# A change to a kernel

A Trainium2 kernel in raw Bass. Each change is traced through the code before it is run; then its result is given, and at the end why.

## The inputs

From the reference program:

~~~python
D_MODEL = 1024
BATCH = 1
SEQ = 256
DEPTH = 2
D_PLE = 256
HEAD_DIM = 64
FOX_WIDTH = D_MODEL // 2
FOX_HEADS = FOX_WIDTH // HEAD_DIM
HGRN_WIDTH = D_MODEL // 2
HGRN_HEADS = HGRN_WIDTH // HEAD_DIM
HGRN_KEY_DIM = HEAD_DIM
HGRN_VAL_DIM = HEAD_DIM
D_MIX = FOX_WIDTH + HGRN_WIDTH
IN_SPLIT_SIZES = (FOX_WIDTH, FOX_WIDTH, FOX_WIDTH, FOX_HEADS, HGRN_WIDTH, HGRN_WIDTH, HGRN_WIDTH, HGRN_WIDTH)
D_IN = sum(IN_SPLIT_SIZES)
IN_SPLIT_IDX = tuple(int(v) for v in np.cumsum(IN_SPLIT_SIZES)[:-1])
Q_BLOCK = 128
CHUNK = 64
D_FF = 2816
N_EXPERTS = 8
TOP_K = 2
D_EXPERT = 3584
N_DENSE = (DEPTH + 1) // 2
N_MOE = DEPTH // 2
EPS = 1e-6
kernel_name = "hybrid_fox_hgrn2_moe_ple_trunk"
_drawn_inputs = setup_inputs
def setup_inputs(seed: int = 0) -> dict:
    key = jax.random.key(seed)
    ks = jax.random.split(key, 21)
    def nrm(k, shape, scale):
        return jax.random.normal(k, shape, jnp.float32) * scale
    def gain(k, shape):
        return 1.0 + nrm(k, shape, 0.02)
    return {
        'x': nrm(ks[0], (BATCH, SEQ, D_MODEL), 1.0),
        'p': nrm(ks[1], (DEPTH, BATCH, SEQ, D_PLE), 1.0),
        'w_in': nrm(ks[2], (DEPTH, D_MODEL, D_IN), D_MODEL ** -0.5),
        'fox_gate_bias': 2.0 + nrm(ks[3], (DEPTH, FOX_HEADS), 0.5),
        'fox_out_gain': gain(ks[4], (DEPTH, FOX_WIDTH)),
        'hgrn_lb_logits': nrm(ks[5], (DEPTH, HGRN_WIDTH), 0.1),
        'hgrn_out_gain': gain(ks[6], (DEPTH, HGRN_WIDTH)),
        'w_out': nrm(ks[7], (DEPTH, D_MIX, D_MODEL), D_MIX ** -0.5),
        'mix_norm_gain': gain(ks[8], (DEPTH, D_MODEL)),
        'ffn_norm_gain': gain(ks[9], (DEPTH, D_MODEL)),
        'ple_norm_gain': gain(ks[10], (DEPTH, D_MODEL)),
        'w_ffn_gate': nrm(ks[11], (N_DENSE, D_MODEL, D_FF), D_MODEL ** -0.5),
        'w_ffn_up': nrm(ks[12], (N_DENSE, D_MODEL, D_FF), D_MODEL ** -0.5),
        'w_ffn_down': nrm(ks[13], (N_DENSE, D_FF, D_MODEL), D_FF ** -0.5),
        'w_router': nrm(ks[14], (N_MOE, D_MODEL, N_EXPERTS), D_MODEL ** -0.5),
        'w_exp_gate': nrm(ks[15], (N_MOE, N_EXPERTS, D_MODEL, D_EXPERT), D_MODEL ** -0.5),
        'w_exp_up': nrm(ks[16], (N_MOE, N_EXPERTS, D_MODEL, D_EXPERT), D_MODEL ** -0.5),
        'w_exp_down': nrm(ks[17], (N_MOE, N_EXPERTS, D_EXPERT, D_MODEL), D_EXPERT ** -0.5),
        'w_ple': nrm(ks[18], (DEPTH, D_PLE, D_MODEL), D_PLE ** -0.5),
        'w_ple_gate': nrm(ks[19], (DEPTH, D_MODEL, D_MODEL), D_MODEL ** -0.5),
        'final_norm_gain': gain(ks[20], (D_MODEL,)),
    }
def setup_inputs(seed=0):
    import zlib
    import numpy as np
    out = dict(_drawn_inputs(seed))
    spreads = {}
    factors = {'hgrn_out_gain': 4.846,
     'ple_norm_gain': 40.115,
     'final_norm_gain': 25.621,
     'ffn_norm_gain': 2.877,
     'fox_out_gain': 2.723}
    for name, (base, spread) in spreads.items():
        noise = np.random.default_rng([zlib.crc32(name.encode()), seed]).standard_normal(out[name].shape)
        drawn = base * np.exp(spread * noise) if base else spread * noise
        out[name] = __import__('jax').numpy.asarray(drawn.astype(out[name].dtype))
    for name, factor in factors.items():
        out[name] = (out[name] * factor).astype(out[name].dtype)
    return out
~~~

## The kernel

This version passes the check below. Parts that the changes do not touch are left out, as marked.

~~~python
from contextlib import ExitStack
import concourse.bass as bass
from concourse import mybir
P = 128
DEPTH = 2
SEQ = 256
TT = SEQ // P
D = 1024
KT = D // P
DPLE = 256
PKT = DPLE // P
HD = 64
# ... lines 13 to 20 left out
HALF = KT // 2
CHUNK = HALF * NC
# ... lines 23 to 31 left out
LEVELS = [1, 2, 4, 8, 16, 32, 64]
# ... lines 33 to 41 left out
COL = dict(fq=0, fk=W, fv=2 * W, fg=3 * W, hq=3 * W + NH, hf=4 * W + NH, hi=5 * W + NH, hg=6 * W + NH)
IN_ORDER = ["hg", "hf", "hq", "fq", "fk", "hi", "fv"]
# ... lines 44 to 77 left out
STATIC = static_chunks()
# ... lines 79 to 83 left out
def split_before(turn):
    return 4 * turn - (4 if turn > TURN_NORM[MOE_NORM] else 0)
# ... lines 86 to 91 left out
def trunk(nc, x, p, w_in, fox_gate_bias, fox_out_gain, hgrn_lb_logits, hgrn_out_gain, w_out,
# ... lines 93 to 95 left out
    with ctx:
# ... lines 97 to 108 left out
        uTh = sb("uTh", [P, KT, SEQ], F32R)
        uTl = sb("uTl", [P, KT, SEQ], F32R)
# ... lines 111 to 121 left out
        before = sb("before", [P, P])
        ones = sb("ones", [P, SEQ])
# ... lines 124 to 183 left out
        uTeh, uTel = uTh[:, :, 0:P], uTl[:, :, 0:P]
# ... lines 185 to 188 left out
        def bank(b, *shape):
            if len(shape) == 2:
                return psum[b][:, 0:shape[0] * shape[1]].rearrange("p (a b) -> p a b", a=shape[0])
            return psum[b][:, :]
# ... lines 193 to 219 left out
        hi_a = sem("hi_a")
# ... lines 221 to 228 left out
        small_in = sem("small_in")
# ... lines 230 to 233 left out
        consts = sem("consts")
# ... lines 235 to 237 left out
        zeroed = sem("zeroed")
        vec_T = sem("vec_T")
        vec_ready = sem("vec_ready")
        dchain = sem("dchain")
# ... lines 242 to 248 left out
        uh_ready = sem("uh_ready")
        uT_ready = sem("uT_ready")
# ... lines 251 to 257 left out
        tile0_in = sems("tile0_in", DEPTH)
# ... lines 259 to 284 left out
        def source(key):
# ... lines 286 to 288 left out
            if kind == "in":
                return rows_of(w_in[l], hf * HALF, HALF, COL[c], NC)
            if kind == "out":
                return rows_of(w_out[l], hf * HALF, HALF, c * NC, NC)
            if kind in ("fg", "fu"):
# ... lines 294 to 296 left out
                return rows_of(w, hf * HALF, HALF, c * NC, NC)
# ... lines 298 to 301 left out
            return rows_of(w_ple_gate[l], hf * HALF, HALF, c * NC, NC)
# ... lines 303 to 310 left out
        def _(sp):
            for t in range(TT):
                sp.dma_start(h[:, t, :], x[0, t * P:(t + 1) * P, :]).then_inc(x_in[t], 16)
            for n, key in enumerate(STATIC):
                src = source(key)
                if n == RAW:
# ... lines 317 to 319 left out
                    with nc.allow_non_contiguous_dma(reason="a few gate biases, one per partition"):
                        for c0 in (0, HD):
                            sp.dma_start(bias[c0:c0 + NH, :], fox_gate_bias.rearrange("l h -> h l")).then_inc(small_in, 16)
                    sp.dma_start(wr[:, :, :], w_router[0].rearrange("(k p) e -> p k e", p=P)).then_inc(small_in, 16)
# ... lines 324 to 326 left out
            def expert(i, e):
                for n, (kind, r, hf) in enumerate(EXP_ORDER):
# ... lines 329 to 332 left out
                    else:
                        w = w_exp_gate if kind == "g" else w_exp_up
                        src = w[0, bass.ds(e, 1), hf * HALF * P:(hf + 1) * HALF * P, r * NC:(r + 1) * NC]
                    s = (NSTATIC + n) % RAW
                    sp.dma_start(as_k(raw[:, s, :], 2 if kind == "d" else HALF),
# ... lines 338 to 357 left out
        def _(pool):
# ... lines 359 to 366 left out
            for t in (masks, before, pick):
                v = t[:, :, :] if len(t.shape) == 3 else t[:, :]
                nc.gpsimd.memset(v, 0.0).then_inc(zeroed, 1)
            nc.gpsimd.memset(causal[:, :], 0.0).then_inc(zeroed, 1)
            nc.gpsimd.memset(ones[:, :], 1.0).then_inc(zeroed, 1)
            nc.gpsimd.memset(scores[:, :, :, :], 0.0).then_inc(zeroed, 1)
            nc.gpsimd.iota(iota[:, :], pattern=[[1, P]], base=0, channel_multiplier=0,
                           allow_small_or_imprecise_dtypes=True).then_inc(consts, 1)
# ... lines 375 to 379 left out
            pool.wait_ge(zeroed, ZEROED)
            nc.gpsimd.affine_select(out=causal[:, :], in_=causal[:, :], compare_op=ALU.is_ge, fill=NEG,
                                    base=0, pattern=[[-1, P]], channel_multiplier=1).then_inc(consts, 1)
            nc.gpsimd.affine_select(out=before[:, :], in_=before[:, :], compare_op=ALU.is_ge, fill=1.0,
                                    base=0, pattern=[[-1, P]], channel_multiplier=1).then_inc(consts, 1)
            nc.gpsimd.affine_select(out=pick[:, :, :], in_=pick[:, :, :], compare_op=ALU.not_equal, fill=1.0,
                                    base=0, pattern=[[-1, NH], [0, P]], channel_multiplier=1).then_inc(consts, 1)
            pool.wait_ge(consts, 4)
            nc.gpsimd.affine_select(out=pick[:, :, :], in_=pick[:, :, :], compare_op=ALU.not_equal, fill=1.0,
                                    base=-HD, pattern=[[-1, NH], [0, P]], channel_multiplier=1).then_inc(consts, 1)
            nc.gpsimd.affine_select(out=masks[:, NL - 1, :], in_=masks[:, NL - 1, :], compare_op=ALU.not_equal,
                                    fill=1.0, base=0, pattern=[[-1, P]], channel_multiplier=1).then_inc(consts, 1)
            built = 6
            for i, m in enumerate(LEVELS):
                nb = P // (2 * m)
                v = masks[:, i, :].rearrange("p (b u m) -> p b u m", u=2, m=m)[:, :, 1, :]
                nc.gpsimd.affine_select(out=v, in_=v, compare_op=ALU.is_ge, fill=1.0, base=-m,
                                        pattern=[[-2 * m, nb], [0, m]], channel_multiplier=1).then_inc(consts, 1)
                built += 1
                pool.wait_ge(consts, built)
                nc.gpsimd.affine_select(out=v, in_=v, compare_op=ALU.is_ge, fill=0.0, base=0,
                                        pattern=[[-2 * m, nb], [0, m]], channel_multiplier=1).then_inc(consts, 1)
                built += 1
            assert built == CONSTS
# ... lines 404 to 425 left out
        def _(act):
# ... lines 427 to 444 left out
            def hi_upto(m):
                while ahead[0] <= min(m, NSTATIC - 1):
                    n = ahead[0]
                    act.wait_ge(filled[n % RAW], 16 * fills(n))
                    if n >= SPLIT:
                        act.wait_ge(consumed, n - SPLIT + 1)
                    nc.scalar.activation(whi[:, n % SPLIT, :], raw[:, n % RAW, :], ACT.Copy).then_inc(hi_a, 1)
                    ahead[0] += 1
            def hi_parts(turn, t):
                for q in range(2):
                    act.wait_ge(tmp_ready, 4 * turn + 2 * t + q + 1)
                    s = slice(t * P, (t + 1) * P)
                    nc.scalar.activation(uTh[:, 4 * q:4 * q + 4, s], uT[:, 4 * q:4 * q + 4, s], ACT.Copy).then_inc(uh_ready, 1)
# ... lines 458 to 473 left out
            def head_root(l, j):
                c = slice(j * NH, (j + 1) * NH)
                act.wait_ge(hms[l], j + 1)
                nc.scalar.activation(hy[:, c], hm[:, c], ACT.Ln).then_inc(hln[l], 1)
                act.wait_ge(hln[l], j + 1)
                nc.scalar.activation(hy[:, c], hy[:, c], ACT.Exp, scale=-0.5).then_inc(hry[l], 1)
            def head_hi(l, j):
                half, t = 1 - j // 2, j % 2
                act.wait_ge(tmp_ready, 4 * TURN_MIX[l] + j + 1)
                s = (slice(None), slice(4 * half, 4 * half + 4), slice(t * P, (t + 1) * P))
                nc.scalar.activation(uTh[s], uT[s], ACT.Copy).then_inc(uh_ready, 1)
            def mixer(l):
                first = STATIC.index(("in", l, "hg", 0))
# ... lines 487 to 490 left out
                hi_upto(first + 3)
                out_of(hgate[:, 0, :], bank(0), ACT.Silu, 1.0, tile0_in[l], 1)
                out_of(hgate[:, 1, :], bank(1), ACT.Silu, 1.0, consumed, first + 2)
                nc.scalar.preload_act_table(ACT.Sigmoid)
                hi_upto(first + 4)
                for c in range(2):
                    b = bank((3 + c) % 4, 2, SEQ)
                    act.wait_ge(consumed, first + 3 + c)
                    nc.scalar.activation(fT[:, 2 * c:2 * c + 2, :], b, ACT.Sigmoid)
                    nc.scalar.activation(keyT[:, 2 * c:2 * c + 2, :], b, ACT.Sigmoid, scale=-1.0).then_inc(proj_a[l], 1)
                    hi_upto(first + 5 + c)
# ... lines 502 to 509 left out
                hi_upto(first + 8)
                for j, (to, scale) in enumerate(((hqT, 1.0), (qT, HD ** -0.5), (kT, 1.0))):
                    for c in range(2):
                        u = 5 + 2 * j + c
                        out_of(to[:, 2 * c:2 * c + 2, :], bank(u % 4, 2, SEQ), ACT.Copy, scale, consumed, first + u)
                        hi_upto(first + u + (4 if j == 0 and c == 0 else 5))
                for par in range(2):
                    act.wait_ge(lev[l], 2 * (STEPS - 1) + par + 1)
                    nc.scalar.activation(cross[:, par::2, :], bank(step_bank(STEPS - 1) + par, NP, P), ACT.Copy).then_inc(cross_ready[l], 1)
                hi_upto(first + 16)
                out_of(hv[:, 0, :], bank(3), ACT.Copy, 1.0, tile0_in[l], 2)
                unit_exp(l, 0)
                unit_exp(l, 1)
                out_of(hv[:, 1, :], bank(0), ACT.Copy, 1.0, consumed, first + 12)
                hi_upto(first + 17)
                pT_out(l, 0)
                pT_out(l, 1)
                unit_exp(l, 2)
                unit_exp(l, 3)
                head_square(l, 0, HGRN_BANK[0], hgrn_o[l], 1)
                head_root(l, 0)
                head_square(l, 1, HGRN_BANK[1], hgrn_o[l], 2)
                out_of(fv[:, 0, :], bank(1), ACT.Copy, 1.0, tile0_in[l], 3)
                pT_out(l, 2)
                pT_out(l, 3)
                head_root(l, 1)
                unit_exp(l, 4)
                unit_exp(l, 5)
                head_hi(l, 0)
                out_of(fv[:, 1, :], bank(2), ACT.Copy, 1.0, consumed, first + 14)
                pT_out(l, 4)
                pT_out(l, 5)
                head_hi(l, 1)
                head_square(l, 2, FOX_BANK[0], fox_o[l], 1)
# ... lines 544 to 552 stand in the diff
                nc.scalar.activation(pT[0][:, :, :], bank(P_BANK[l], PKT, SEQ), ACT.Copy).then_inc(pT_hi[l], 1)
            def gate(l, t, n, *ready):
                act.wait_ge(*ready)
                nc.scalar.activation(sig[:, t, n * NC:(n + 1) * NC], bank(4 + 2 * t + n), ACT.Sigmoid).then_inc(ple_sig[l], 1)
            def turn_hi(i, r):
                act.wait_ge(exT_ps, i * EXR + (r + 1))
                nc.scalar.activation(exhT[r % 2][0], bank(4, 4, P), ACT.Copy).then_inc(exT_hi, 1)
            act.wait_ge(eps_ready, 1)
            for t in range(TT):
                act.wait_ge(x_in[t], 16)
                norm(0, t)
            for t in range(TT):
                hi_upto(t)
                hi_parts(TURN_NORM[0], t)
            mixer(0)
            out0 = STATIC.index(("out", 0, *OUT_ORDER[0]))
            nc.scalar.preload_act_table(ACT.Sqrt)
            hi_upto(out0 + 5)
            act.wait_ge(h_ready[1], 2)
            norm(1, 0)
            hi_upto(out0 + 6)
            hi_parts(TURN_NORM[1], 0)
            hi_upto(out0 + 7)
            act.wait_ge(h_ready[1], 4)
            norm(1, 1)
            nc.scalar.preload_act_table(ACT.Silu)
            hi_upto(out0 + 8)
# ... lines 580 to 582 left out
            def silu(r):
                n = ff_halves(r) * NC // 2
                end = done(("fg", 0, r, ff_halves(r) - 1))
                hi_upto(end + 1)
# ... lines 587 to 591 left out
            def hidden_hi(r):
                nt = 2 * ff_halves(r)
                hi_upto(done(("fg", 0, r + 1, 0) if r + 1 < FFR else ("fu", 0, r, ff_halves(r) - 1)) + 1)
# ... lines 595 to 602 left out
            hi_upto(pe0 - 1)
# ... lines 604 to 607 left out
            hi_upto(pe0 + 1)
# ... lines 609 to 611 left out
            hi_upto(pe0 + 2)
# ... lines 613 to 616 left out
            hi_upto(pe0 + 4)
            hi_parts(TURN_NORM[2], 1)
            gate(0, 0, 0, first_gate[0], 1)
            hi_upto(pe0 + 5)
# ... lines 621 to 625 left out
            hi_upto(pe0 + 6)
# ... lines 627 to 634 left out
            def hi(n, i):
# ... lines 636 to 638 left out
                nc.scalar.activation(whi[:, s % SPLIT, :], raw[:, s % RAW, :], ACT.Copy).then_inc(hi_a, 1)
# ... lines 640 to 649 left out
            hi_upto(NSTATIC - 1)
# ... lines 651 to 706 left out
        def _(dve):
# ... lines 708 to 722 left out
            def lo_upto(m):
                while split_to[0] <= min(m, NSTATIC - 1):
                    dve.wait_ge(hi_a, split_to[0] + 1)
                    lo_part(split_to[0])
                    split_to[0] += 1
            def norm_root(k, t):
                c = slice(t, t + 1)
# ... lines 730 to 736 left out
            def norm(k, t):
                norm_root(k, t)
                normed(t)
            def normed(t):
                V.tensor_scalar(un[:, t, :], h[:, t, :], ry[:, t:t + 1], rt[:, t:t + 1], ALU.mult, ALU.mult).then_inc(un_ready, 1)
# ... lines 742 to 750 left out
            def gains(turn, t, row):
                gained(turn, t, row)
                gains_rest(turn, t)
            def gained(turn, t, row):
                for q in range(2):
                    dve.wait_ge(uT_psum, 4 * turn + 2 * t + q + 1)
# ... lines 757 to 759 left out
            def gains_rest(turn, t):
                for q in range(2):
                    s = (slice(None), slice(4 * q, 4 * q + 4), slice(t * P, (t + 1) * P))
                    dve.wait_ge(uh_ready, split_before(turn) + 2 * t + q + 1)
                    V.tensor_tensor(uTl[s], uT[s], uTh[s].bitcast(F32), ALU.subtract).then_inc(uT_ready, 1)
# ... lines 765 to 783 left out
            def choose(t):
                c = slice(t * NE, (t + 1) * NE)
# ... lines 786 to 789 left out
                link(V.tensor_copy(topf[:, c], topi[:, c]))
                V.tensor_scalar(oh1[:, c], iota[:, 0:NE], topf[:, t * NE:t * NE + 1], None, ALU.is_equal).then_inc(dchain, 1)
                chain[0] += 1
                link(V.tensor_scalar(oh2[:, c], iota[:, 0:NE], topf[:, t * NE + 1:t * NE + 2], None, ALU.is_equal))
            def add_to_h(t, n, of, ready):
                hv_ = h[:, t, n * NC:(n + 1) * NC]
                V.tensor_tensor(hv_, of, hv_, ALU.add).then_inc(ready, 1)
            def halves(v, m):
                f = v.rearrange("p a b -> p (a b)").rearrange("p (b u m) -> p b u m", u=2, m=m)
                return f[:, :, 1, :], f[:, :, 0, :]
            def lower_bounds():
                dve.wait_ge(lb_exp, 1)
                link(V.tensor_tensor(lbc, lbb[:, 0:NP], lbb[:, NP:2 * NP], ALU.add))
                link(V.reciprocal(lbc, lbc))
                link(V.memset(lb[:, 0, :], 0.0))
                link(V.tensor_tensor(lb[:, 1, :], lbb[:, NP:2 * NP], lbc, ALU.mult))
                link(V.tensor_scalar(oml[:, :, :], lb[:, :, :], -1.0, 1.0, ALU.mult, ALU.add))
            def mixer(l):
                first = STATIC.index(("in", l, "hg", 0))
                lo_upto(first + 5)
                dve.wait_ge(proj_a[l], 4)
                if l == 1:
                    for m in range(NP):
                        V.tensor_scalar(fT[:, m, :], fT[:, m, :], oml[:, l, m:m + 1], lb[:, l, m:m + 1], ALU.mult, ALU.add).then_inc(dchain, 1)
                        chain[0] += 1
                    for m in range(NP):
                        V.tensor_scalar(keyT[:, m, :], keyT[:, m, :], oml[:, l, m:m + 1], None, ALU.mult).then_inc(
# ... lines 817 to 822 stand in the diff
                if l == 0:
                    lower_bounds()
                lo_upto(first + 6)
                for m in LEVELS[:-1]:
                    pair = spans[m].rearrange("p (b u) -> p b u", u=2)
                    link(V.tensor_tensor(spans[2 * m], pair[:, :, 0], pair[:, :, 1], ALU.mult))
                dve.wait_ge(fg_ln[l], 1)
                link(V.scalar_tensor_tensor(small_fg[0], small_fg[0], 0.0, small_fg[1], ALU.min, ALU.subtract))
                link(V.tensor_tensor_scan(small_fg[1], ones[:, :], small_fg[0], 0.0, ALU.mult, ALU.add))
                V.tensor_scalar(negc[:, :], small_fg[1], -1.0, None, ALU.mult).then_inc(negc_ready[l], 1)
                def unit_max(u):
                    t, par, heads = UNITS[u]
                    dve.wait_ge(logits[l], u + 1)
                    n = NC // len(heads)
                    s3 = bank(SBANK[u], len(heads), n)
                    cm = causal[:, :].unsqueeze(1).to_broadcast([P, len(heads), P])
                    link(V.tensor_tensor(s3[:, :, n - P:n], s3[:, :, n - P:n], cm, ALU.add))
                    c0 = t * NH + heads[0]
                    V.tensor_reduce(nmax[:, c0:c0 + 2 * len(heads) - 1:2], s3, AX, ALU.max, negate=True).then_inc(nmax_ready[l], 1)
                def decay(i):
                    m = LEVELS[i]
                    dve.wait_ge(lev[l], 2 * (i + 3))
                    pair = spans[m].rearrange("p (b u) -> p b u", u=2)
                    nb = NP * SEQ // (2 * m)
                    later, earlier = (pair[:, :, k].unsqueeze(2).to_broadcast([P, nb, m]) for k in (1, 0))
                    (_, kl), (qu, _) = halves(keyT, m), halves(qP, m)
# ... lines 849 to 867 left out
                def mean_square(j):
                    c = slice(j * NH, (j + 1) * NH)
# ... lines 870 to 878 left out
                def head_norm(j):
                    half, t = 1 - j // 2, j % 2
                    c = slice(j * NH, (j + 1) * NH)
                    dve.wait_ge(hms[l], j + 1)
                    dve.wait_ge(hry[l], j + 1)
                    refine(hm[:, c], hy[:, c], ht[:, c])
                    v = un[:, t, half * W:(half + 1) * W]
                    vt = v.rearrange("p (h d) -> p h d", h=NH)
                    y = hy[:, c].unsqueeze(2).to_broadcast([P, NH, HD])
                    if half == 0:
                        V.tensor_tensor(vt, bank(FOX_BANK[t], NH, HD), y, ALU.mult).then_inc(mix_ready[l], 1)
                    else:
                        link(V.tensor_tensor(vt, bank(HGRN_BANK[t], NH, HD), y, ALU.mult))
                        V.tensor_tensor(v, v, hgate[:, t, :], ALU.mult).then_inc(mix_ready[l], 1)
                def head_part(j):
                    half, t = 1 - j // 2, j % 2
                    return slice(None), slice(4 * half, 4 * half + 4), slice(t * P, (t + 1) * P)
                def head_gained(j):
                    half, t = 1 - j // 2, j % 2
                    row = (ROW_FOX if half == 0 else ROW_HGRN) + l * NP
                    dve.wait_ge(uT_psum, 4 * TURN_MIX[l] + j + 1)
                    g = vec[:, row:row + 4].unsqueeze(2).to_broadcast([P, 4, P])
                    V.tensor_tensor(uT[head_part(j)], bank((FOX_BANK if half == 0 else HGRN_BANK)[t], 4, P), g, ALU.mult).then_inc(tmp_ready, 1)
                def head_rest(j):
                    s = head_part(j)
                    dve.wait_ge(uh_ready, split_before(TURN_MIX[l]) + j + 1)
                    V.tensor_tensor(uTl[s], uT[s], uTh[s].bitcast(F32), ALU.subtract).then_inc(uT_ready, 1)
                lo_upto(first + 9)
# ... lines 907 to 912 stand in the diff
                decay(0)
                take(2)
                decay(1)
                take(3)
                lo_upto(first + 11)
                decay(2)
                take(4)
                decay(3)
                take(5)
                lo_upto(first + 12)
                decay(4)
                take(6)
                decay(5)
                take(7)
                lo_upto(first + 13)
                decay(6)
                take(8)
                lo_upto(first + 14)
                unit_max(0)
                unit_max(1)
                lo_upto(first + 15)
                unit_max(2)
                unit_max(3)
                lo_upto(first + 16)
                mean_square(0)
                unit_max(4)
# ... lines 939 to 956 stand in the diff
                dve.wait_ge(pT_hi[l], 1)
                V.tensor_tensor(pT[1][:, :, :], bank(P_BANK[l], PKT, SEQ), pT[0][:, :, :].bitcast(F32), ALU.subtract).then_inc(pT_rd[l], 1)
            def add_ple(l, t, n):
                dve.wait_ge(ple_sig[l], 2 * t + n + 1)
                s = slice(n * NC, (n + 1) * NC)
                link(V.tensor_tensor(prod[:, t, s], bank(2 * t + n), sig[:, t, s], ALU.mult))
                V.tensor_tensor(h[:, t, s], h[:, t, s], prod[:, t, s], ALU.add).then_inc(h_ready[3 * l + 3], 1)
            def first_vectors():
                dve.wait_ge(vec_T, 1)
                V.tensor_copy(vec[:, :], bank(0)[:, 0:P]).then_inc(vec_ready, 1)
                dve.wait_ge(vec_ready, 1)
# ... lines 968 to 977 stand in the diff
            l0, l1 = (vec[:, ROW_LB + l * NP:ROW_LB + (l + 1) * NP] for l in range(2))
            link(V.tensor_tensor(lbc, l0, l1, ALU.max))
# ... lines 980 to 987 stand in the diff
            dve.wait_ge(first_out[0], 1)
            add_to_h(0, 0, bank(0), h_ready[1])
            lo_upto(out0 + 4)
            dve.wait_ge(first_out[0], 2)
            add_to_h(0, 1, bank(2), h_ready[1])
            norm(1, 0)
            lo_upto(out0 + 5)
            gains(TURN_NORM[1], 0, norm_rows(1))
            dve.wait_ge(consumed, done(("out", 0, 0, 0)))
            add_to_h(1, 0, bank(1), h_ready[1])
            lo_upto(out0 + 6)
            dve.wait_ge(consumed, done(("out", 0, 1, 0)))
            add_to_h(1, 1, bank(3), h_ready[1])
            norm(1, 1)
            lo_upto(out0 + 7)
            gains(TURN_NORM[1], 1, norm_rows(1))
            def hidden(r):
                n = ff_halves(r) * NC // 2
                lo_upto(done(("fu", 0, r, ff_halves(r) - 1)) + 1)
                for t in range(TT):
                    dve.wait_ge(ffsil, 2 * r + t + 1)
                    dve.wait_ge(consumed, done(("fu", 0, r, ff_halves(r) - 1)))
                    V.tensor_tensor(ffh[t][:, 0:n], bank(2 + t)[:, 0:n], ffs[t][:, 0:n], ALU.mult).then_inc(ffh_ready, 1)
            def hidden_lo(r):
                nt = 2 * ff_halves(r)
                lo_upto(done(("fu", 0, r, ff_halves(r) - 1)) + (2 if r + 1 < FFR else 1))
# ... lines 1014 to 1022 left out
            lo_upto(pe0 - 1)
# ... lines 1024 to 1027 left out
            lo_upto(pe0)
# ... lines 1029 to 1033 left out
            lo_upto(pe0 + 1)
# ... lines 1035 to 1038 left out
            lo_upto(pe0 + 2)
            norm(2, 1)
            lo_upto(pe0 + 4)
            gains(TURN_NORM[2], 1, norm_rows(2))
            add_ple(0, 0, 0)
            lo_upto(pe0 + 5)
            add_ple(0, 0, 1)
            norm(3, 0)
            lo_upto(pe0 + 6)
# ... lines 1048 to 1052 left out
            def lo(n, i):
                dve.wait_ge(hi_a, i * EXP_LOADS + (NSTATIC + n + 1))
                lo_part(NSTATIC + n)
            mixer(1)
            lo_upto(NSTATIC - 1)
# ... lines 1058 to 1078 left out
            for t in range(TT):
                c = slice(t * NE, (t + 1) * NE)
# ... lines 1081 to 1084 left out
            for t in range(TT):
                c = slice(t * NE, (t + 1) * NE)
# ... lines 1087 to 1163 left out
        def _(pe):
            T = nc.tensor
# ... lines 1166 to 1168 left out
            def transposes(t):
                for q in range(2):
                    for c in range(4):
                        last = T.transpose(bank(4 + 2 * t + q, 4, P)[:, c, :], un[:, t, (4 * q + c) * P:(4 * q + c + 1) * P], ident[:, :])
                    last.then_inc(uT_psum, 1)
            def product(o, sth, stl, mvh, mvl, start, stop):
                T.matmul(o, sth, mvh, start=start, stop=False)
                T.matmul(o, sth, mvl, start=False, stop=False)
                return T.matmul(o, stl, mvh, start=False, stop=stop)
            def parts(n, k):
                return as_k(whi[:, n % SPLIT, :], k), as_k(wlo[:, n % RAW, :], k)
            def arrived(key):
                n = STATIC.index(key)
                pe.wait_ge(lo_ready, n + 1)
                return parts(n, source(key).shape[1])
            def one_tile(o, w, t, hf, nk):
                wh, wl = w
                s = slice(t * P, (t + 1) * P)
                for k in range(nk):
                    kk = hf * HALF + k
                    last = product(o, uTh[:, kk, s], uTl[:, kk, s], wh[:, k, :], wl[:, k, :], start=kk == 0, stop=kk == KT - 1)
# ... lines 1190 to 1194 left out
            def mixer(l):
# ... lines 1196 to 1206 left out
                def transposed(name, c, between=None):
                    o = bank(begin(), 2, SEQ)
                    wh, wl = arrived(("in", l, name, c))
                    for m in range(2):
                        s = slice(m * P, (m + 1) * P)
                        for k in range(KT):
                            last = product(o[:, m, :], wh[:, k, s], wl[:, k, s], uTh[:, k, :], uTl[:, k, :],
# ... lines 1214 to 1217 left out
                def quarter(name, b, t, hf):
                    last = one_tile(bank(b), arrived(("in", l, name, hf)), t, hf, HALF)
                    if t == TT - 1:
                        last.then_inc(consumed, 1)
                    elif hf == 1:
                        last.then_inc(tile0_in[l], 1)
                def forget(c0, n):
                    pe.wait_ge(wfg_in[l], 32)
                    for k in range(KT):
                        last = T.matmul(bank(2)[:, c0:c0 + n], wfg[:, k, :], uT[:, k, c0:c0 + n], start=k == 0, stop=k == KT - 1)
                    if c0 + n == SEQ:
                        last.then_inc(fgp[l], 1)
                def step(s):
# ... lines 1231 to 1238 left out
                    if 2 <= s < STEPS - 1:
                        m = LEVELS[s - 2]
                        for t in range(TT):
                            for hp in range(NP):
                                for par in range(2):
                                    b = bank(b0 + par, TT * NP, HD)
                                    r = slice(par * HD, (par + 1) * HD)
                                    later = qP[r, hp, t * P:(t + 1) * P].rearrange("p (b u m) -> p b u m", u=2, m=m)[:, :, 1, :]
                                    last = T.matmul(b[:, t * NP + hp, :], keyT[r, hp, t * P:(t + 1) * P], later, start=True, stop=True)
# ... lines 1248 to 1251 left out
                    for hp in range(NP):
                        for par in range(2):
                            b = bank(b0 + par, NP, P)
                            r = slice(par * HD, (par + 1) * HD)
                            last = T.matmul(b[:, hp, :], keyT[r, hp, ts_ * P:(ts_ + 1) * P],
# ... lines 1257 to 1259 left out
                def pair_logits(i):
                    if i == 0:
                        pe.wait_ge(consts, CONSTS)
# ... lines 1263 to 1270 left out
                    t, _, some = UNITS[u0]
                    n = NC // len(some)
                    for j in range(len(some)):
                        both = []
                        for u in (u0, u0 + 1):
                            both.append((bank(SBANK[u])[:, j * n:(j + 1) * n], slice(UNITS[u][1] * HD, (UNITS[u][1] + 1) * HD), UNITS[u][2][j]))
                        for o, r, hd in both:
                            T.matmul(o, qT[r, hd // 2, t * P:(t + 1) * P], kT[r, hd // 2, 0:n], start=True, stop=False)
                        for o, r, hd in both:
                            last = T.matmul(o, pick[r, hd, :], negc[r, 0:n], start=False, stop=True)
                            if j == len(some) - 1:
                                last.then_inc(logits[l], 1)
                def pair_turn(i):
                    for u in (2 * i, 2 * i + 1):
                        pe.wait_ge(probs_ready[l], sum(len(UNITS[k][2]) for k in range(u + 1)))
                        for c in range(4):
                            last = T.transpose(bank(SBANK[u], 4, P)[:, c, :], probs[u % 2][:, c * P:(c + 1) * P], ident[:, :])
                        last.then_inc(pT_psum[l], 1)
                def attend(t):
# ... lines 1290 to 1292 left out
                    for u in ((0, 1) if t == 0 else (2, 3, 4, 5)):
                        for i, hd in enumerate(UNITS[u][2]):
                            for kt in range(nk):
                                last = T.matmul(bank(FOX_BANK[t])[:, hd * HD:(hd + 1) * HD], probsT[u][:, i * nk + kt, :],
                                                fv[:, kt, hd * HD:(hd + 1) * HD], start=kt == 0, stop=kt == nk - 1)
                    last.then_inc(fox_o[l], 1)
                def recur(t):
                    pe.wait_ge(proj_a[l], 11 + t)
                    pe.wait_ge(lev_d[l], 2 * (STEPS - 1))
                    if t == 1:
                        pe.wait_ge(cross_ready[l], 2)
                    for hd in range(NH):
                        o = bank(HGRN_BANK[t])[:, hd * HD:(hd + 1) * HD]
                        if t == 1:
                            T.matmul(o, cross[:, hd, :], hv[:, 0, hd * HD:(hd + 1) * HD], start=True, stop=False)
                        last = T.matmul(o, scores[:, t, hd, :], hv[:, t, hd * HD:(hd + 1) * HD], start=t == 0, stop=True)
                    last.then_inc(hgrn_o[l], 1)
                def head_turn(j):
                    half, t = 1 - j // 2, j % 2
                    pe.wait_ge(mix_ready[l], j + 1)
                    for c in range(4):
                        k = 4 * half + c
                        last = T.transpose(bank((FOX_BANK if half == 0 else HGRN_BANK)[t], 4, P)[:, c, :],
                                           un[:, t, k * P:(k + 1) * P], ident[:, :])
                    last.then_inc(uT_psum, 1)
                def out_part(n, hf, t):
                    pe.wait_ge(uT_ready, split_before(TURN_MIX[l]) + 2 * (1 - hf) + t + 1)
                    wh, wl = arrived(("out", l, n, hf))
                    s = slice(t * P, (t + 1) * P)
                    for k in range(HALF):
                        kk = hf * HALF + k
                        last = product(bank(2 * n + t), uTh[:, kk, s], uTl[:, kk, s], wh[:, k, :], wl[:, k, :],
                                       start=hf == 1 and k == 0, stop=hf == 0 and k == HALF - 1)
                    if t == 1:
# ... lines 1327 to 1340 stand in the diff
                        forget(t * P, P)
                        if t == 0:
                            norm(3, 1)
                begin()
                for c in range(2):
                    transposed("hf", c)
                if l == 0:
                    forget(0, SEQ)
                for c in range(2):
                    transposed("hq", c)
                transposed("fq", 0, lambda: step(0))
                step(1)
                transposed("fq", 1, lambda: step(2))
                step(3)
                transposed("fk", 0, lambda: step(4))
                step(5)
                transposed("fk", 1, lambda: step(6))
                step(7)
                b0 = begin()
                quarter("hi", b0, 0, 0)
                step(8)
                b1 = begin()
                quarter("hi", b1, 1, 0)
                step(9)
                quarter("hi", b0, 0, 1)
                pair_logits(0)
                quarter("hi", b1, 1, 1)
                pair_logits(1)
                b0 = begin()
                quarter("fv", b0, 0, 0)
# ... lines 1371 to 1373 left out
                quarter("fv", b1, 1, 0)
                pair_logits(2)
                recur(1)
                quarter("fv", b0, 0, 1)
                pair_turn(1)
                head_turn(0)
                quarter("fv", b1, 1, 1)
# ... lines 1381 to 1386 left out
                pe.wait_ge(uT_ready, split_before(TURN_MIX[l]) + 2)
# ... lines 1388 to 1397 left out
            def turn_p(l):
                pe.wait_ge(p_in[l], 16)
                for t in range(TT):
                    for k in range(PKT):
                        last = T.transpose(bank(P_BANK[l], PKT, SEQ)[:, k, t * P:(t + 1) * P], pn[:, t, k * P:(k + 1) * P], ident[:, :])
                last.then_inc(pT_ps[l], 1)
            def embed(l, w, t):
                wh, wl = w
                s = slice(t * P, (t + 1) * P)
                for n in range(2):
                    c = slice(n * NC, (n + 1) * NC)
                    for k in range(PKT):
                        last = product(bank(2 * t + n), pT[0][:, k, s], pT[1][:, k, s], wh[:, k, c], wl[:, k, c],
# ... lines 1411 to 1413 left out
            def gated(l, chunk_in, turn_next):
                ready = split_before(TURN_NORM[3 * l + 2])
                pe.wait_ge(uT_ready, ready + 2)
                for n, hf in QUARTERS:
                    last = one_tile(bank(4 + n), chunk_in(1 + 2 * n + hf), 0, hf, HALF)
# ... lines 1419 to 1422 left out
                pe.wait_ge(uT_ready, ready + 4)
                for n, hf in QUARTERS:
                    one_tile(bank(6 + n), chunk_in(1 + 2 * n + hf), 1, hf, HALF).then_inc(consumed, 1)
# ... lines 1426 to 1429 left out
            T.transpose(bank(0)[:, 0:P], rows[:, :], ident[:, :]).then_inc(vec_T, 1)
# ... lines 1431 to 1433 left out
            def gate_up(kind, r, hf):
                b0 = 0 if kind == "fg" else 2
                both_tiles([bank(b0 + t) for t in range(TT)], arrived((kind, 0, r, hf)), hf, HALF)
            def turn_hidden(r):
                for t in range(TT):
                    pe.wait_ge(ffh_ready, 2 * r + t + 1)
                    for c in range(2 * ff_halves(r)):
                        last = T.transpose(bank(2 + t, 4, P)[:, c, :], ffh[t][:, c * P:(c + 1) * P], ident[:, :])
                    last.then_inc(ffT_ps, 1)
            def down_part(w, t, cc, c, of, start, stop):
                wh, wl = w
                for n in range(2):
                    s = slice(n * NC, (n + 1) * NC)
                    last = product(bank(4 + 2 * t + n), of[0][:, t, cc, :], of[1][:, t, cc, :], wh[:, c, s], wl[:, c, s],
                                   start=start, stop=stop)
                return last
            def down(r):
                pe.wait_ge(ffT_ready, 2 * r + 2)
                for hf in range(2):
                    w = arrived(("fd", 0, r, hf))
# ... lines 1454 to 1457 left out
            for t in range(TT):
                pe.wait_ge(uT_ready, split_before(TURN_NORM[1]) + 2 * t + 2)
                for kind, b0 in (("fg", 0), ("fu", 2)):
                    for hf in range(2):
                        last = one_tile(bank(b0 + t), arrived((kind, 0, 0, hf)), t, hf, HALF)
# ... lines 1463 to 1476 left out
            for t in range(TT):
                last = one_tile(bank(t)[:, 0:NC // 2], arrived(("fg", 0, L, 0)), t, 0, KT)
# ... lines 1479 to 1482 left out
            both_tiles([bank(2 + t)[:, 0:NC // 2] for t in range(TT)], arrived(("fu", 0, L, 0)), 0, KT)
            for t in range(TT):
                for hf in range(2):
                    w = arrived(("fd", 0, L - 1, hf))
# ... lines 1487 to 1495 left out
                w = arrived(("fd", 0, L, 0))
# ... lines 1497 to 1504 left out
            for t in range(TT):
                embed(0, arrived(PLE0[0]), t)
            gated(0, lambda k: arrived(PLE0[k]), lambda: norm(3, 0))
            mixer(1)
            pe.wait_ge(small_in, 48)
            turn_p(1)
            for t in range(TT):
# ... lines 1512 to 1514 left out
                for k in range(KT):
                    last = T.matmul(bank(0)[:, t * NE:(t + 1) * NE], uT[:, k, t * P:(t + 1) * P], wr[:, k, :], start=k == 0, stop=k == KT - 1)
# ... lines 1517 to 1520 left out
            T.matmul(bank(RANKS)[:, 0:NE], before[:, :], s0, start=True, stop=True)
            T.matmul(bank(RANKS)[:, NE:2 * NE], one, s0, start=True, stop=False)
            T.matmul(bank(RANKS)[:, NE:2 * NE], before[:, :], s1, start=False, stop=True)
            T.matmul(bank(RANKS)[:, 2 * NE:3 * NE], one, s0, start=True, stop=False)
            T.matmul(bank(RANKS)[:, 2 * NE:3 * NE], one, s1, start=False, stop=True).then_inc(ranks, 1)
            def rows_of_item(i):
                pe.wait_ge(sel_ready, i * 2 + 2)
                for t in range(TT):
                    last = T.matmul(bank(7)[:, 0:1], sel[:, t, :], iitem[:, 2 + t:3 + t], start=t == 0, stop=t == TT - 1)
                last.then_inc(row_ps, 1)
            def turn_tokens(i):
                pe.wait_ge(xg_in, i * 16 + 16)
                for q in range(2):
                    for c in range(4):
                        k = 4 * q + c
                        last = T.transpose(bank(TOKENS[q], 4, P)[:, c, :], xg[:, k * P:(k + 1) * P], ident[:, :])
# ... lines 1537 to 1542 left out
            with pe.Fori(0, n_items) as i:
                def chunk_in(n, k):
                    pe.wait_ge(lo_ready, i * EXP_LOADS + (NSTATIC + n + 1))
                    return parts(NSTATIC + n, k)
                def turn(r):
                    pe.wait_ge(exh_ready, i * EXR + (r + 1))
                    for c in range(4):
                        last = T.transpose(bank(4, 4, P)[:, c, :], exh[r % 2][:, c * P:(c + 1) * P], ident[:, :])
# ... lines 1551 to 1553 left out
                for n, (kind, r, hf) in enumerate(EXP_ORDER):
                    if kind == "d":
# ... lines 1556 to 1559 left out
                        wh, wl = chunk_in(n, 2)
                        end = n == EXP_LOADS - 1
                        for c, q in [(c, q) for c in range(2) for q in range(2)]:
                            cc = 2 * hf + c
                            s = slice(q * NC, (q + 1) * NC)
                            last = product(bank(5 + q), exhT[r % 2][0][:, cc, :], exhT[r % 2][1][:, cc, :], wh[:, c, s], wl[:, c, s],
                                           start=r == 0 and cc == 0, stop=end and c == 1)
                    else:
                        if hf == 0 and r >= 2:
                            pe.wait_ge(exh_ready, i * EXR + (r - 1))
                        wh, wl = chunk_in(n, HALF)
                        for k in range(HALF):
                            kk = hf * HALF + k
                            last = product(bank((0 if kind == "g" else 2) + r % 2), uTeh[:, kk, :], uTel[:, kk, :],
                                           wh[:, k, :], wl[:, k, :], start=kk == 0, stop=kk == KT - 1)
                    last.then_inc(consumed, 1)
                    if kind == "g" and hf == 0 and r >= 1:
                        turn(r - 1)
# ... lines 1578 to 1581 left out
                    if n == LAST_UP + 1:
                        turn(EXR - 1)
            def tail_in(k):
                pe.wait_ge(lo_ready, n_items * EXP_LOADS + (NSTATIC + k + 1))
                return parts(NSTATIC + k, PKT if k == 0 else HALF)
# ... lines 1587 to 1593 left out
UNITS = [(0, 0, [0, 2, 4, 6]), (0, 1, [1, 3, 5, 7]),
# ... lines 1595 to 1604 left out
ZEROED = 6
CONSTS = 6 + 2 * len(LEVELS)
# ... lines 1607 to 1628 left out
~~~

## The check

Each version is built for the chip and then run in the instruction-level simulator with its race detector on. The run must end, and the outputs must be finite and agree with the reference within bounds. A version can fail by a data race, a semaphore race, a deadlock, NaN or inf, wrong values, a read of memory that it has not written, or a refusal by the build. The simulator fills memory that was never written with NaN and refuses most reads of bytes that still belong to an earlier tile.

## Change 1, to the kernel above

~~~diff
--- before.py
+++ after.py
@@ -544,9 +544,11 @@
                 if l == 1:
                     act.dma_start(gainrow, ffn_norm_gain[1].rearrange("(a d) -> a d", a=1).to_broadcast([P, D])).then_inc(gainrow_in, 16)
                 head_root(l, 2)
+                hi_upto(first + 18)
                 head_square(l, 3, FOX_BANK[1], fox_o[l], 2)
+                head_root(l, 3)
                 head_hi(l, 2)
-                head_root(l, 3)
+                hi_upto(first + 19)
                 head_hi(l, 3)
             def p_hi(l):
                 act.wait_ge(pT_ps[l], 1)
@@ -817,6 +819,8 @@
                             key_ready if m == NP - 1 else dchain, 1)
                         chain[0] += 0 if m == NP - 1 else 1
                 dve.wait_ge(fgp[l], 1)
+                if l == 0:
+                    dve.wait_ge(small_in, 48)
                 link(V.tensor_scalar(small_fg[0], bank(2)[:, 0:SEQ], bias[:, l:l + 1], None, ALU.add))
                 link(V.tensor_scalar(small_fg[1], small_fg[0], -1.0, None, ALU.mult))
                 V.tensor_tensor(small_fg[1], small_fg[1], small_fg[0], ALU.min).then_inc(fg_abs[l], 1)
@@ -907,6 +911,8 @@
                 dve.wait_ge(proj_a[l], 6)
                 V.tensor_tensor(qP, hqT, fT, ALU.mult).then_inc(x_ready[l], 1)
                 dve.wait_ge(x_ready[l], 1)
+                if l == 0:
+                    dve.wait_ge(consts, CONSTS)
                 take(0)
                 lo_upto(first + 10)
                 take(1)
@@ -939,18 +945,20 @@
                 unit_max(5)
                 head_norm(0)
                 mean_square(1)
+                lo_upto(first + 17)
                 head_norm(1)
                 head_gained(0)
-                lo_upto(first + 17)
                 head_rest(0)
                 head_gained(1)
                 head_rest(1)
                 mean_square(2)
                 head_norm(2)
+                lo_upto(first + 18)
                 mean_square(3)
+                head_norm(3)
                 head_gained(2)
-                head_norm(3)
                 head_rest(2)
+                lo_upto(first + 19)
                 head_gained(3)
                 head_rest(3)
             def p_lo(l):
@@ -968,10 +976,10 @@
             norm(0, 0)
             norm_root(0, 1)
             first_vectors()
+            normed(1)
             gained(TURN_NORM[0], 0, norm_rows(0))
             lo_upto(0)
             gains_rest(TURN_NORM[0], 0)
-            normed(1)
             lo_upto(1)
             gained(TURN_NORM[0], 1, norm_rows(0))
             gains_rest(TURN_NORM[0], 1)
@@ -980,8 +988,6 @@
             V.tensor_tensor(lba[:, 0:NP], l0, lbc, ALU.subtract).then_inc(dchain, 1)
             chain[0] += 1
             V.tensor_tensor(lba[:, NP:2 * NP], l1, lbc, ALU.subtract).then_inc(lb_max, 1)
-            dve.wait_ge(small_in, 48)
-            dve.wait_ge(consts, CONSTS)
             mixer(0)
             out0 = STATIC.index(("out", 0, *OUT_ORDER[0]))
             lo_upto(out0 + 3)
@@ -1327,14 +1333,39 @@
                         last.then_inc(consumed, 1)
                     elif hf == 0:
                         last.then_inc(first_out[l], 1)
+                def early_tile(b):
+                    s = slice(0, P)
+                    for hf in range(2):
+                        pe.wait_ge(uh_ready, 2)
+                        pe.wait_ge(hi_a, hf + 1)
+                        wh, _ = parts(hf, HALF)
+                        for k in range(HALF):
+                            kk = hf * HALF + k
+                            T.matmul(bank(b), uTh[:, kk, s], wh[:, k, :], start=kk == 0, stop=False)
+                    _, wl = arrived(("in", l, "hg", 0))
+                    for k in range(HALF):
+                        T.matmul(bank(b), uTh[:, k, s], wl[:, k, :], start=False, stop=False)
+                    pe.wait_ge(uT_ready, 2)
+                    for hf in range(2):
+                        wh, _ = parts(hf, HALF)
+                        for k in range(HALF):
+                            T.matmul(bank(b), uTl[:, hf * HALF + k, s], wh[:, k, :], start=False, stop=False)
+                    _, wl = arrived(("in", l, "hg", 1))
+                    for k in range(HALF):
+                        last = T.matmul(bank(b), uTh[:, HALF + k, s], wl[:, k, :], start=False, stop=k == HALF - 1)
+                    last.then_inc(tile0_in[l], 1)
                 turn = TURN_NORM[3 * l]
-                pe.wait_ge(uT_ready, split_before(turn) + 2)
+                if l == 1:
+                    pe.wait_ge(uT_ready, split_before(turn) + 2)
                 for t in range(TT):
                     if t == 1:
                         pe.wait_ge(uT_ready, split_before(turn) + 4)
                     b = begin()
-                    for hf in range(2):
-                        quarter("hg", b, t, hf)
+                    if l == 0 and t == 0:
+                        early_tile(b)
+                    else:
+                        for hf in range(2):
+                            quarter("hg", b, t, hf)
                     if l == 1:
                         if t == 0:
                             pe.wait_ge(h_ready[3], 3)
~~~

### Trace

**Step 1. The diff by hunk.**
- ACT mixer tail: adds `hi_upto(first + 18)` and `hi_upto(first + 19)`, and puts `head_root(l, 3)` before `head_hi(l, 2)`. Touches whi, hi_a, hry, uh_ready.
- DVE mixer, before the bias add: `small_in` wait of 48 for l = 0.
- DVE, before `take(0)`: `consts` wait for l = 0.
- DVE mixer tail: `lo_upto(first + 17)` earlier, new `lo_upto` of 18 and 19, and `head_norm(3)` before `head_gained(2)`. Touches un, uT, mix_ready, tmp_ready.
- DVE start: `normed(1)` before `gained(..., 0, ...)`.
- DVE before `mixer(0)`: both waits removed.
- PE: `early_tile` computes hg tile 0 of layer 0 from uh_ready, hi_a, lo_ready and uT_ready; the first uT_ready wait becomes l = 1 only.

**Step 2. ACT tail: can the new hi_upto calls block?**
Chunk n waits for `consumed >= n - SPLIT + 1`. SPLIT is not printed. The seven projections fill first to first+13, and the out chunks follow. `hi_upto(first + 16)` stands before the hv tile 0 copy. `recur` waits on proj_a and stands before fv's later quarters, so that call points to SPLIT of at least 5. With 5, chunk first+18 needs consumed first+14, and ACT already waited for that in the fv[:, 1] copy. Chunk first+19 needs first+15, the first out chunk. `out_part(n, 1, t)` needs uT_ready for heads 0 and 1 only, and `head_hi` 0 and 1 are earlier on ACT. All head_square and head_root calls are also earlier, so a PE order that puts head turns first is fed too. A larger SPLIT waits for less.

**Step 3. ACT against DVE in the tail.**
`lo_upto(first + 17)` needs hi_a first+18; ACT gives it before `pT_out(l, 0)`. `lo_upto(first + 18)` needs the cast after `head_root(l, 2)`, whose hms count 3 comes from `mean_square(2)`, earlier on DVE. `mean_square(3)` then needs `head_square(l, 3)`, next on ACT. `head_norm(3)` needs hry 4, and `head_root(l, 3)` now precedes `head_hi(l, 2)`, which waits for tmp_ready from `head_gained(2)`. Had it stayed behind `head_hi`, this would be a cycle; the swap closes it. `lo_upto(first + 19)` needs the cast after `head_hi(l, 2)`, which needs only `head_gained(2)`. No cycle appears.

**Step 4. Does head_norm(3) before head_gained(2) clobber data?**
It reads FOX_BANK[1] and writes un tile 1, first half. `head_gained(2)` reads FOX_BANK[0]. mix_ready still rises in order 3, 4, and `head_turn(j)` waits for j + 1. The hm, hy and ht slices are separate columns per j. These are different bytes.

**Step 5. normed(1) moved.**
`norm_root(0, 1)` precedes it as before. It writes un[:, 1]; the transposes of tile 0 read un[:, 0]. un_ready keeps its order, and the tile 1 transposes only become possible sooner.

**Step 6. early_tile.**
uh_ready 2 means `hi_parts(TURN_NORM[0], 0)` finished both quarters, so uTh[:, 0:8, 0:128] is written. ACT is the only engine that raises it. hi_a 1 and 2 cover whi slots 0 and 1; the wlo reads go through `arrived`; uTl follows `uT_ready >= 2`. The terms are uTh·whi (8 k), uTh·wlo (4 + 4) and uTl·whi (8), the same 24 products as two quarters. Start is set only at kk = 0 and stop only at the last matmul. tile0_in[0] gets its single increment, and consumed still comes only from tile 1, so neither whi nor wlo is recycled early.
Could bank 0 still hold the vec transpose that DVE reads? uh_ready depends on tmp_ready from `gained`, and that follows `dve.wait_ge(vec_ready, 1)` after the copy from bank 0. The early start does not overtake that read. For t = 1 the uT_ready 4 wait remains.

**Step 7. The removed small_in wait.**
The first printed DVE use is `bias[:, l:l + 1]`; the new wait of 48 stands right in front of it. The router matmul on PE has its own wait of 48. This one moved safely.

**Step 8. The removed consts wait: which Pool-made buffers does DVE read before take(0)?**
The printed Pool lines write masks, before, pick, causal, ones, scores and iota. On DVE, causal is read in `unit_max`, after the new wait. The masks and scores work belongs with `take`, also after it; iota is read in `choose`, much later. ones is read here:
`link(V.tensor_tensor_scan(small_fg[1], ones[:, :], small_fg[0], 0.0, ALU.mult, ALU.add))`.
The scan stands after `dve.wait_ge(fg_ln[l], 1)` and before `qP = hqT * fT`, so before the new `dve.wait_ge(consts, CONSTS)`. In the old order, consts at 20 implied `pool.wait_ge(zeroed, ZEROED)`, hence the ones memset was complete. Now DVE reaches the scan without it.

**Step 9. Does another chain order the memset before the scan?**
The memset raises only `zeroed`, and the one printed wait on zeroed is Pool's. DVE's waits up to the scan are vec_T, uT_psum, uh_ready, hi_a, lb_exp, proj_a, fgp, small_in and fg_ln. These come from PE, ACT and SP. PE's printed consts wait is in `pair_logits(0)`, after `forget(0, SEQ)` has raised fgp, so it gives nothing to this scan. small_in comes from SP DMAs. The Trainium skill's overview says engines run in parallel and synchronise only through semaphores, so time elapsed is no order.
A transitive edge could hide in left-out lines: the ident build, the producer of wfg_in, or ACT's Ln block at 502 to 509. An ident signal built ahead of the printed memsets would not cover ones, because ones is memset later in the Pool stream. The printed lines show no edge.

**Step 10. Weighing.**
The tail reorder and early_tile close on their counts. What remains is the layer 0 scan reading ones with no printed order after Pool's memset. In time the memset probably finishes long before, so values would be right, but the race detector would report the unordered write and read. A left-out Pool-fed wait is the main way this forecast would be wrong. The forecast is a data race on `ones`.

Verdict before the run: it fails with a data race (chance of passing: 36 in 100).

### Result

The version failed with a data race.

~~~text
RaceCondition: Single-core race (core 0)
READ(ones) without proper synchronization with prior op WRITE(ones) which is Pool instruction #16, but this READ is only synchronized with Pool instructions through #11.
Prior Instruction I-841 :  PL Memset out=[dt.float32@ones_set:[[256, 128], [1, 256]]] mode=Const constant=1065353216  update:S[zeroed]++1
Current Instruction I-2042 : DVE TensorScalarPtr wait:S[dchain]>=24 out=[dt.float32@fgt_set+256:[[512, 128], [1, 256]]] in=[dt.float32@ones_set:[[256, 128], [1, 256]], 0, dt.float32@fgt_set:[[512, 128], [1, 256]]] op0=AluOpType.mult reverse0=False op1=AluOpType.add reverse1=False apply_transpose=False is_tensor_scalar_addr=False is_scalar_tensor_tensor=True is_tensor_tensor_scan=True negate_second_output=False  update:S[dchain]++1
~~~

## Trying a fix

Step 8 found it: the READ, I-2042, is the layer 0 scan on DVE, and the WRITE, I-841, is Pool instruction #16, the memset of `ones`; DVE is synchronised with Pool only through #11. The scan needs `zeroed` at `ZEROED`; the later `consts` wait covers the other printed readers.

~~~diff
--- before.py
+++ after.py
@@ -833,4 +833,6 @@
                 dve.wait_ge(fg_ln[l], 1)
                 link(V.scalar_tensor_tensor(small_fg[0], small_fg[0], 0.0, small_fg[1], ALU.min, ALU.subtract))
+                if l == 0:
+                    dve.wait_ge(zeroed, ZEROED)
                 link(V.tensor_tensor_scan(small_fg[1], ones[:, :], small_fg[0], 0.0, ALU.mult, ALU.add))
                 V.tensor_scalar(negc[:, :], small_fg[1], -1.0, None, ALU.mult).then_inc(negc_ready[l], 1)
~~~

The six printed Pool memsets each raise `zeroed` by 1, so the count of 6 is reached only after the one of `ones`, and Pool already waits for the same count without anything from DVE. No deadlock or extra count follows. The `consts` wait still precedes `take(0)`. What remains is a fault in left-out lines, or one in `early_tile` or the mixer tail that this race hid; both closed on their counts, so a pass is likely. Chance of passing: 86 in 100.

The patched version passed the check.

The run confirms the race on `ones` is gone and finds no second fault behind it; the patched version was not run on a chip. The patch cures the fault with a real edge from the Pool memset to the scan. Waiting for all six also holds the scan for the `scores` memset, which the scan does not need; every hunk of the change stays. The printed lines show no other DVE read of a Pool-made buffer between the old and the new place of the `consts` wait. No run tested `early_tile` or the mixer tail alone.

## Why change 1 failed

The deciding rule, that engines are ordered only through semaphores, is the Trainium skill's (the architecture overview). Before the change, `dve.wait_ge(consts, CONSTS)` before `mixer(0)` protected the scan: its count is reached only after `pool.wait_ge(zeroed, ZEROED)`.

On a chip the same edge is missing, so stale `ones` is possible. The memset likely finishes long before the scan, and whether harm would appear is not run.

The trace in hindsight. The forecast was right, and step 8 decided it.

Step 9 is false where it says "DVE's waits up to the scan are vec_T, uT_psum, ...": the printed `dve.wait_ge(vec_ready, 1)` is missing from the list, and so is the wait on `dchain` that the message shows on the scan itself. DVE itself raises both in the printed code, so the finding stands.

Step 2 guessed SPLIT; steps 3 and 8 lean on left-out bodies of `mean_square` and `take`. Step 9's doubt about a hidden edge is settled by the message: no left-out wait ordered the memset before the scan. The patched version passes with the reordered tail and `early_tile` in place.

To carry over. When a wait on another engine's setup work is moved later, list every buffer that engine writes and find the first access of each, read or write, between the old and new places. One left in that gap, such as `ones` here, needs a wait there or another chain of waits that orders the read after the write.
